# A change to a kernel

A Trainium2 kernel in raw Bass. Each change is traced through the code before it is run; then its result is given, and at the end why.

## The inputs

From the reference program:

~~~python
D_MODEL = 1024
BATCH = 1
SEQ = 512
DEPTH = 1
D_MIX = D_MODEL
HEAD_DIM = 64
RWKV_WIDTH = D_MIX // 2
SB_WIDTH = D_MIX - RWKV_WIDTH
RWKV_HEADS = RWKV_WIDTH // HEAD_DIM
SB_HEADS = SB_WIDTH // HEAD_DIM
DECAY_LORA = 64
ICLR_LORA = 64
SHIFT_COLS = 3 * RWKV_WIDTH + DECAY_LORA + ICLR_LORA
RWKV_COLS = SHIFT_COLS + RWKV_WIDTH
SB_COLS = 4 * SB_WIDTH
IN_COLS = RWKV_COLS + SB_COLS
Q_BLOCK = 128
NORM_EPS = 1e-6
GN_EPS = 64e-5
N_MIXERS = 4
CHUNK = 64
CONV_K = 5
PLE_DIM = 256
GDN_QK_HEADS = 8
GDN_V_HEADS = 16
GDN_HEAD_DIM = 128
GDN_KEY_WIDTH = GDN_QK_HEADS * GDN_HEAD_DIM
GDN_VAL_WIDTH = GDN_V_HEADS * GDN_HEAD_DIM
GDN_CONV_CH = 2 * GDN_KEY_WIDTH + GDN_VAL_WIDTH
GDN_IN = GDN_CONV_CH + GDN_VAL_WIDTH + 4 * GDN_V_HEADS
M2_D_INNER = 2 * D_MODEL
M2_HEAD_DIM = 64
M2_HEADS = M2_D_INNER // M2_HEAD_DIM
M2_GROUPS = 4
M2_HEADS_PER_GROUP = M2_HEADS // M2_GROUPS
M2_STATE = 128
M2_CONV_CH = M2_D_INNER + 2 * M2_GROUPS * M2_STATE
HG_EXPAND = 128
GLA_HEADS = 4
def setup_inputs(seed=0):
    out = dict(first_inputs(seed))
    for name, value in second_inputs(seed + 1).items():
        if name != "x":
            out[name + "_2"] = value
    return out
def setup_inputs(seed=0):
    import zlib
    import numpy as np
    out = dict(_drawn_inputs(seed))
    spreads = {}
    factors = {'decay_w2': 3.48,
     'k_k': 6.434,
     'k_a': 4.229,
     'rwkv_ln_w': 4.797,
     'rwkv_ln_b': 7.968,
     'sb_norm_g': 4.571,
     'gdn_norm_w_2': 5.218,
     'moe_b_group_2': 140.477,
     'moe_b_router_2': 18.805}
    for name, (base, spread) in spreads.items():
        noise = np.random.default_rng([zlib.crc32(name.encode()), seed]).standard_normal(out[name].shape)
        drawn = base * np.exp(spread * noise) if base else spread * noise
        out[name] = jnp.asarray(drawn.astype(out[name].dtype))
    for name, factor in factors.items():
        out[name] = (out[name] * factor).astype(out[name].dtype)
    return out
~~~

## The kernel

This version passes the check below. Parts that the changes do not touch are left out, as marked.

~~~python
from contextlib import ExitStack
import math
import numpy as np
import concourse.bass as bass
from concourse import mybir
F32 = mybir.dt.float32
BF16 = mybir.dt.bfloat16
U8 = mybir.dt.uint8
U32 = mybir.dt.uint32
I32 = mybir.dt.int32
ALU = mybir.AluOpType
ACT = mybir.ActivationFunctionType
X_AXIS = mybir.AxisListType.X
P = 128
SEQ, D = 512, 1024
NT = SEQ // P
ND = D // P
HD = 64
# ... lines 19 to 29 left out
NEXP, NGRP, EPG, HID = 32, 4, 8, 256
PLE = 256
LEVELS = 7
# ... lines 33 to 38 left out
        self.per = self.names.get("per iteration")
        self.owed = 0
    def step(self, name=None):
        self.k += 1
        if name is not None:
            self.names[name] = self.k
        n, self.owed = 1 + self.owed, 0
        return self.sem, self.unit * n
# ... lines 47 to 57 left out
    def at(self, name, i=None):
        if "steps" in self.names or "per iteration" in self.names:
            return self.sem, self.value(self.names[name], i)
        return self.sem, self.value(self.names.get(name, 1), i)
# ... lines 62 to 77 left out
def repeat(ap, n):
    return ap.unsqueeze(1).to_broadcast([ap.shape[0], n, ap.shape[1]])
def build(nc, a, out, book):
# ... lines 81 to 88 left out
    hT = sb("hT", [P, ND, SEQ])
    yT = sb("yT", [P, 2 * ND, SEQ])
    W = sb("W", [P, 2, 6 * D])
    ident = sb("ident", [P, P])
    ones = sb("ones", [P, P])
# ... lines 94 to 96 left out
    LT = sb("LT", [P, P])
# ... lines 98 to 109 left out
    ps = ctx.enter_context(nc.psum_tensor("ps", [P, 8, 512], F32))
    FIXED, FSLOTS = 4, P // 2
# ... lines 112 to 116 left out
    MAXIT = (MAXT + 1) // 2
    NTAB = 2 * MAXIT + 2
    NOROW = 4096
# ... lines 120 to 122 left out
    def take(*shape):
        n = math.prod(shape)
        ap = arena[:, cut[0]:cut[0] + n]
        cut[0] += n
        assert cut[0] <= arena.shape[1], cut[0]
        if len(shape) == 2:
            return ap.rearrange("p (a b) -> p a b", a=shape[0])
        if len(shape) == 3:
            return ap.rearrange("p (a b c) -> p a b c", a=shape[0], b=shape[1])
        if len(shape) == 4:
            return ap.rearrange("p (a b c d) -> p a b c d", a=shape[0], b=shape[1], c=shape[2])
        return ap
# ... lines 135 to 139 left out
    def rows(name):
# ... lines 141 to 181 left out
    def _(act):
        act.preload_act_table_set("natural_log_exp_and_others")
        act.dma_start(crow[0:ND, :], rows("c")).then_inc(c_in, 16)
        for name, at, n in PARAMS:
# ... lines 186 to 206 left out
        for k in range(ND):
            act.wait_ge(*su_pe.at(f"x^T {k}"))
            act.activation(hT[:, k, :], ps[:, (k + 2) % 8, :], ACT.Identity, scale=gs[:, k:k + 1],
                           bias=modc[:, k:k + 1]).then_inc(*su_act.step(f"h {k}"))
        su_act.close()
    @runs("gpsimd")
    def _(pool):
        def link(ins, name=None):
            ins.then_inc(*su_pool.step(name))
            pool.wait_ge(*su_pool.last())
# ... lines 217 to 238 left out
        for lv in range(LEVELS - 1):
            half = 1 << lv
# ... lines 241 to 304 left out
        def link(ins, name=None):
            ins.then_inc(*su_dve.step(name))
            dve.wait_ge(*su_dve.last())
# ... lines 308 to 329 left out
        link(dve.scalar_tensor_tensor(out=gs, in0=modc[:, 8:16], scalar=1.0, in1=par[:, PAR_G:PAR_G + 8],
                                      op0=ALU.add, op1=ALU.mult), "scales")
# ... lines 332 to 407 left out
        t, h, mm = bank // 2, bank % 2, None
# ... lines 409 to 420 left out
        for j, c0 in enumerate(wq_cols):
# ... lines 422 to 459 left out
    def _(pe):
# ... lines 461 to 495 left out
        def body(n, last):
# ... lines 497 to 522 left out
            def remainders(h):
                pe.wait_ge(*rw_dve.at(f"sb sp {h}", n))
                for j in range(NT):
                    o = OFF[j]
                    pe.matmul(ZP[h][:, o:o + WID[j]], NGE2[:], spl[h][:, o:o + WID[j]], start=False, stop=(j == NT - 1),
                              skip_group_check=True)
# ... lines 529 to 532 left out
                pe.matmul(ZP[h][:, OFF[1] + 2 * P:OFF[1] + 3 * P], NON[:], wt[:, h, 2 * P:3 * P], start=False, stop=True,
                          skip_group_check=True)
                pe.matmul(ZP[h][:, OFF[0] + 2 * P:OFF[0] + 4 * P], NON[:], wt[:, h, 0:2 * P], start=False, stop=True,
                          skip_group_check=True).then_inc(*rw_pe.step(f"sb R {h}"))
# ... lines 537 to 609 left out
            for lv in range(1, LEVELS):
                top, joined = lv == LEVELS - 1, lv == LEVELS - 2
# ... lines 612 to 676 left out
            for c in range(NT):
# ... lines 678 to 704 left out
                for part in range(2):
                    for h in range(2):
                        r = slice(h * HD, h * HD + HD)
                        of = tok[:, c, 2, r] if part else U[:, r]
                        mm = pe.matmul(ps[r, 7, cs], of, Q[:, h, c, 2 * part + 1, :], start=(c == 0 and part == 0), stop=(part == 1),
                                       skip_group_check=True)
# ... lines 711 to 731 left out
        def link(ins, name=None):
            ins.then_inc(*S.step(name))
            act.wait_ge(*S.last())
        after(act, SETUP[:2])
        S = lo_act
# ... lines 737 to 752 left out
        S = rw_act
# ... lines 754 to 861 left out
        def link(ins, name=None):
            ins.then_inc(*S.step(name))
            pool.wait_ge(*S.last())
        after(pool, SETUP)
        S = lo_pool
# ... lines 867 to 879 left out
        S = rw_pool
# ... lines 881 to 898 left out
    def _(dve):
        def link(ins, name=None):
            ins.then_inc(*S.step(name))
            dve.wait_ge(*S.last())
# ... lines 903 to 905 left out
        S = lo_dve
# ... lines 907 to 909 left out
        link(dve.scalar_tensor_tensor(out=lora, in0=lora, scalar=mu, in1=loraraw[:, 1:SEQ + 1], op0=ALU.mult, op1=ALU.add))
# ... lines 911 to 921 left out
        S = rw_dve
        rw_dve.credit(dve)
        def body(n, last):
# ... lines 925 to 992 left out
            def turned(lv):
                for h in range(2):
                    dve.wait_ge(*rw_dve.at(f"T {h} {lv - 1}", n))
                    if lv == LEVELS - 2:
                        dve.transpose(Tc[:, h, :, :].rearrange("p c t -> p (c t)"), TTc[:, h, :, :].rearrange("p c t -> p (c t)"))\
                           .then_inc(*rw_dve.step(f"turned {h} {lv}"))
                        continue
                    for to, of, g in ((slice(0, P), slice(0, P), 0), (HALF[0], HALF[1], 1), (HALF[1], HALF[0], 1)):
                        dve.transpose(Tc[to, h, 2 * g:2 * g + 2, :].rearrange("p c t -> p (c t)"),
                                      TTc[of, h, 2 * g:2 * g + 2, :].rearrange("p c t -> p (c t)")).then_inc(*rw_dve.step(f"turned {h} {lv}"))
# ... lines 1003 to 1098 left out
    def _(act):
        def keep_xT(t):
            act.wait_ge(*o1_pe.at(f"x^T {t}"))
            act.activation(hT[:, :, t * P:(t + 1) * P], ps[:, 2 * t:2 * t + 2, :].rearrange("p b (k c) -> p (b k) c", k=4), ACT.Copy)\
               .then_inc(*o1_act.step(f"hT {t}"))
# ... lines 1104 to 1121 left out
        def link(ins, name=None):
            ins.then_inc(*o1_dve.step(name))
            dve.wait_ge(*o1_dve.last())
# ... lines 1125 to 1187 left out
    gate_rows = nc.dram_tensor("gate_rows", (HD, SEQ), F32, kind="Internal").ap()
# ... lines 1189 to 1192 left out
    first = Stage(steps("first_head_products"), steps("first_head_vector"), steps("first_head_scalar"))
# ... lines 1194 to 1213 left out
    def _(sp):
        sp.wait_ge(*o1_pe.at("y 3 1"))
        qkv_cols = ((0, 0, P), (P, D, P), (2 * P, 2 * D, 2 * P))
        for dst, c0, each in qkv_cols:
# ... lines 1218 to 1226 left out
        for d in range(2):
            rows = gate_rows.flatten().rearrange("(a n) -> a n", a=1)[:, 48 * d * SEQ:(48 * d + 2) * SEQ]
            sp.dma_start(XD[:, 2 * d:2 * d + 2, :].rearrange("p b t -> p (b t)"), rows.to_broadcast([P, 2 * SEQ])).then_inc(gr_in.sem, 16)
        sp.wait_ge(*first.pe.at("projected"))
        for dst, c0, each in qkv_cols:
# ... lines 1232 to 1234 left out
        def gate_sums_in(n):
            for d in range(2):
                at = slice((48 * d + 2 * n) * SEQ, (48 * d + 2 * n + 2) * SEQ) if isinstance(n, int) else bass.ds(n * 2 * SEQ + 48 * SEQ * d, 2 * SEQ)
                rows = gate_rows.flatten().rearrange("(a n) -> a n", a=1)[:, at]
# ... lines 1239 to 1257 left out
    def _(pe):
# ... lines 1259 to 1261 left out
        def gate_sums():
# ... lines 1263 to 1271 left out
            mm.then_inc(*ab_pe.step("rows"))
            ab_pe.close()
        def project(s, j, half):
            k0 = PLACE[j]
            if half == 0:
# ... lines 1277 to 1281 left out
                if k0 < 2 and s.ago:
                    pe.wait_ge(*s.ago.act.at("v tokens", s.ago.i))
# ... lines 1284 to 1289 left out
        def z_part(s, t, ks=range(ND)):
            if t == 0 and ks[0] == 0:
                pe.wait_ge(*(gz_in.at("in", s.ago.i) if s.ago else (gz0_in, 16)))
                pe.wait_ge(*s.act.at("norm ln 0", s.i))
                pe.wait_ge(*s.act.at("norm ln 1", s.i))
            for k in ks:
                mm = pe.matmul(ps[:, 4 if t < 2 else 1, 256 * (t % 2):256 * (t % 2) + 256], hT[:, k, t * P:(t + 1) * P],
                               wz[:, k, :], start=(k == 0), stop=(k == ND - 1))
            if t % 2 and ks[-1] == ND - 1:
                mm.then_inc(*s.pe.step("z half" if t == 1 else "z"))
# ... lines 1300 to 1310 left out
        def solved(s, st):
            cc = blocks(st)
            if st == 0:
                pe.wait_ge(*s.ago.dve.at(f"T 1 {LEVELS - 1}", s.ago.i))
                pe.wait_ge(*s.ago.act.at("v tokens", s.ago.i))
                pe.wait_ge(*s.ago.act.at("k tokens", s.ago.i))
# ... lines 1317 to 1341 left out
        def norm(s, j):
# ... lines 1343 to 1345 left out
            if not s.ago:
                pe.wait_ge(*ab_act.at("rows"))
            pe.matmul(ps[:, 3 + PLACE[j], :], ones[:], ctmp[j], start=True, stop=True).then_inc(*s.pe.step(f"norm {j}"))
# ... lines 1349 to 1361 left out
        def v_tokens(s):
# ... lines 1363 to 1369 left out
            mm.then_inc(*s.pe.step("v tokens"))
        def k_tokens(s):
# ... lines 1372 to 1375 left out
            mm.then_inc(*s.pe.step("k tokens"))
# ... lines 1377 to 1387 left out
        def levels(s, scan):
            for lv in range(1, LEVELS):
                top, joined = lv == LEVELS - 1, lv == LEVELS - 2
                for st in range(3):
                    if st < 2:
# ... lines 1393 to 1411 left out
                        if top:
                            pe.wait_ge(*s.act.at(("k tokens", "v tokens")[g], s.i))
                            pe.nop().then_inc(admitted, 1)
                            for m in (0, 2, 1, 3, 4, 6, 5, 7):
                                q = HALF[m % 4 // 2]
                                mm = pe.matmul(small((4, 7)[g], m)[q, :], TTgc[q, g, m, :], ident[q, q], start=True, stop=True)
                            mm.then_inc(*s.pe.step(f"Tt {g} {lv}"))
                    if st == 0 and lv == 1:
                        z_part(s, 2, range(3))
                    if st == 0 and joined:
                        z_part(s, 3, range(2))
                    if st == 1 and top:
# ... lines 1424 to 1431 stand in the diff
                        if not top:
                            pe.wait_ge(*s.dve.at(f"turned {g} {lv}", s.i))
                        pe.nop().then_inc(admitted, 1)
                        for m in (0, 2, 1, 3, 4, 6, 5, 7):
                            if joined:
# ... lines 1437 to 1535 left out
    def _(act):
        def link(ins, S, name=None):
            ins.then_inc(*S.step(name))
            act.wait_ge(*S.last())
        after(act, OUT1)
        S = ab_act
# ... lines 1542 to 1551 left out
        def gate_sums():
            act.wait_ge(*ab_pe.at("rows"))
            for d in range(2):
                r = slice(32 * d, 32 * d + 32)
                act.activation(gcT[r, :], ps[r, 2 + d, :], ACT.Copy).then_inc(*S.step("rows"))
# ... lines 1557 to 1577 left out
        def decay(s, c):
# ... lines 1579 to 1582 left out
            for b in range(4):
                act.activation(at[:, b, :], at[:, b, :], ACT.Abs, bias=pcg[:, 0, c, b:b + 1]).then_inc(*s.act.step(f"abs {c}"))
# ... lines 1585 to 1631 left out
        def keep_y(s, e, ago):
            if ago and s.i == 0:
                return s.act.skip(f"ago y {e}")
            kind = "ago " if ago else ""
            act.wait_ge(*s.pe.at(f"{kind}o^T {e}", s.i))
            k = 2 * ((LOOPS if s.i is None else s.i) - (1 if ago else 0)) + e
            act.activation(yT[:, k, :], ps[:, 3 + e, :], ACT.Copy, scale=nw[:, 0:1]).then_inc(*s.act.step(f"{kind}y {e}"))
# ... lines 1639 to 1750 left out
    def _(dve):
        def link(ins, S, name=None):
            ins.then_inc(*S.step(name))
            dve.wait_ge(*S.last())
        after(dve, OUT1)
        S = ab_dve
# ... lines 1757 to 1779 left out
            link(dve.tensor_tensor(pre[:, 5, :, :], pre[:, 6, :, :], pre[:, 3, :, :], ALU.subtract), S, "sums")
# ... lines 1781 to 1794 left out
            link(dve.tensor_scalar(pcg[:, 0:3, :, :].rearrange("p q t (d e) -> p (q t d) e", d=2), src, 1.0, None, ALU.mult), s.dve, "columns")
# ... lines 1796 to 1896 left out
        def attention(s, c, of):
            dve.wait_ge(*of.act.at(f"D {c}", of.i))
            dve.wait_ge(*of.dve.at("qk masked", of.i))
            for d in range(2):
                dve.tensor_tensor(attnT[:, c, 2 * d:2 * d + 2, :], XD[:, 2 * d:2 * d + 2, c * P:c * P + P],
                                  repeat(qkm[:, c, d, :], 2), ALU.mult).then_inc(*s.dve.step(f"attention {c}"))
# ... lines 1903 to 1906 left out
        def put_blocks(s, g, lv):
# ... lines 1908 to 1910 left out
            if lv < LEVELS - 2:
                dve.wait_ge(*s.dve.at(f"T {g} {lv}", s.i))
                dve.transpose(Tgc[:, g, :, :].rearrange("p m t -> p (m t)"), TTgc[:, g, :, :].rearrange("p m t -> p (m t)"))\
                   .then_inc(*s.dve.step(f"turned {g} {lv + 1}"))
        k_, q_, v0, v1 = ORDER
        def first_level(s, g):
# ... lines 1917 to 1920 left out
            for q in HALF:
                dve.copy_predicated(Tgc[q, g, :, :].rearrange("p (c b) t -> p c b t", c=2), first_block[q, :, :].unsqueeze(1).to_broadcast([HD, 2, 4, HD]),
                                    Nn[q, 2 * g:2 * g + 2, :, q]).then_inc(*s.dve.step(f"turned {g} 1"))
            dve.wait_ge(*s.dve.at(f"turned {g} 1", s.i))
# ... lines 1925 to 2037 left out
    lng, lnb = take(2, D), take(2, D)
    stats = take(NT, 2, 6)
    mv = take(NT, 2)
# ... lines 2041 to 2047 stand in the diff
    e8, e8b, eq8, oh1, oh2 = [take(NT, EPG) for _ in range(5)]
    gmax, gsum4, v1, v2, dd, wa, wb = [take(NT) for _ in range(7)]
    pick = take(2, NT, NEXP)
    both = take(NT, NEXP)
    cnt, starts, held_by, key, pos, big, code = [take(NEXP) for _ in range(7)]
# ... lines 2053 to 2056 left out
    nf = take(1)
# ... lines 2058 to 2060 left out
    pkf, rkf = take(2 * NT, FIXED), take(2 * NT)
# ... lines 2062 to 2068 left out
    xg = yTall[:, 0:2 * D].rearrange("p (b d) -> p b d", b=2)
    xgT = yTall[:, 2 * D:4 * D].rearrange("p (b k t) -> p b k t", b=2, k=ND)
    yrow = yTall[:, 4 * D:6 * D].rearrange("p (b d) -> p b d", b=2)
    Ak = yTall[:, 6 * D:7 * D].rearrange("p (j r) -> p j r", j=2 * NT)
    Bk = yTall[:, 7 * D:7 * D + 2 * NT * NTAB].rearrange("p (j n) -> p j n", j=2 * NT)
# ... lines 2074 to 2076 left out
    idxu = sb("idxu", [P, NTAB], U32)
    idxf = sb("idxf", [P, 2], U32)
    etab = sb("etab", [1, 2 * NTAB], I32)
    nit = sb("nit", [1, 1], I32)
# ... lines 2081 to 2086 left out
    o2_pe, o2_dve, o2_act, o2_pool = steps("out2_products"), steps("out2_vector"), steps("out2_scalar"), steps("out2_pool")
    o2_in = [sem(f"out2_weights_in{s}") for s in range(3)]
    ln_in, rt_in, x2_out, p_in = sem("layernorm_in"), sem("router_in"), sem("x2_rows_out"), sem("p_in")
    KW = ND * HID
    NL = NGRP + NEXP
# ... lines 2092 to 2098 left out
    def weights(b, j, lane, of=piece):
# ... lines 2100 to 2106 left out
    def layernorm(dve, act_steps, S, t, which, name, eps, halves, parts=1):
        def link(ins, n=None):
            ins.then_inc(*S.step(n))
            dve.wait_ge(*S.last())
# ... lines 2111 to 2116 left out
        link(dve.scalar_tensor_tensor(out=xtok[:, t, :], in0=xtok[:, t, :], scalar=mv[:, t, 0:1], in1=lng[:, which, :],
                                      op0=ALU.subtract, op1=ALU.mult))
        dve.wait_ge(*act_steps.at(f"{name} rstd {t}"))
        for i in range(parts):
            cols = slice(D // parts * i, D // parts * (i + 1))
            dve.scalar_tensor_tensor(out=xtok[:, t, cols], in0=xtok[:, t, cols], scalar=lrs[:, t:t + 1], in1=lnb[:, which, cols],
                                     op0=ALU.mult, op1=ALU.add).then_inc(*S.step(f"{name} {t}" if i == parts - 1 else f"{name} {t} half"))
# ... lines 2124 to 2130 left out
    def _(sp):
# ... lines 2132 to 2134 left out
        def keep_rows(t):
            sp.wait_ge(*o2_dve.at(f"x2 {t}"))
# ... lines 2137 to 2139 left out
        for c in range(4):
# ... lines 2141 to 2145 left out
            if c == 3:
                sp.wait_ge(*o2_pe.at("y 0"))
            sp.dma_start(ring[c % 3], w_out2[:, 4 * c:4 * c + 4, :]).then_inc(o2_in[c % 3], 16)
        for w in range(2):
            for dst, name in ((lng, "ln_g_2"), (lnb, "ln_b_2")):
                sp.dma_start(dst[:, w, :], flat(name)[:, w * D:(w + 1) * D].to_broadcast([P, D])).then_inc(ln_in, 16)
# ... lines 2152 to 2158 stand in the diff
        fixed_load(1, 1)
        sp.wait_ge(*o2_pe.at("y 2"))
        fixed_load(1, 2)
        for t in range(NT - 1):
            keep_rows(t)
        sp.wait_ge(*o2_pe.at(f"h {NT - 1}"))
        fixed_load(1, 0)
        keep_rows(NT - 1)
        sp.wait_ge(*o2_pe.at("logits"))
        fixed_load(0, 0)
        sp.dma_start(ptok, a["p_2"][0, 0].rearrange("(t p) c -> p t c", p=P)).then_inc(p_in, 16)
    @runs("tensor")
    def _(pe):
        def turn_x2(t):
# ... lines 2173 to 2187 stand in the diff
            for t in range(NT):
                if c == 3 and t == NT - 1:
                    turn_x2(0)
                for h in range(2):
# ... lines 2192 to 2196 left out
                                       stop=(c == 3 and k == 3))
                    if c == 3:
                        mm.then_inc(*o2_pe.step(f"h {t}" if h else f"half {t}"))
            if c < 3:
# ... lines 2201 to 2217 stand in the diff
        pe.matmul(ps[:, 7, 0:NT * NEXP], LT[:], both.rearrange("p t e -> p (t e)"), start=False, stop=True, skip_group_check=True)\
          .then_inc(*o2_pe.step("ranks"))
        for k in range(2):
            pe.wait_ge(*o2_dve.at(f"fixed rows {k}"))
            for j in range(NT * k, NT * k + NT):
                mm = pe.matmul(ps[0:FSLOTS, 6, 0:FIXED], rows_a[:, j, :], rows_b[:, j, :], start=(j == 0), stop=(j == 2 * NT - 1))
        mm.then_inc(*o2_pe.step("fixed indices"))
        pe.wait_ge(*o2_dve.at("compared"))
        pe.matmul(ps[:, 5, 0:NEXP], ones[0:NEXP, :], cmpd[0:NEXP, :], start=True, stop=True).then_inc(*o2_pe.step("order"))
        pe.wait_ge(*o2_dve.at("table ends"))
        for lane in range(2):
            mm = pe.matmul(ps[0:1, 4, NTAB * lane:NTAB * lane + NTAB], etf[:, lane:lane + 1], ident[:, 0:NTAB], start=True, stop=True)
        mm.then_inc(*o2_pe.step("table"))
# ... lines 2231 to 2236 stand in the diff
        after(act, GDN)
        rsqrt_of(act, o2_dve, o2_act, 0, "x2")
        rsqrt_of(act, o2_dve, o2_act, 1, "x2")
        keep_xT(0)
        rsqrt_of(act, o2_dve, o2_act, 2, "x2")
        keep_xT(1)
        keep_xT(2)
# ... lines 2244 to 2256 stand in the diff
        act.activation(dd, dd, ACT.Exp).then_inc(*o2_act.step("exp experts"))
        o2_act.close()
    @runs("gpsimd")
    def _(pool):
        after(pool, GDN)
        for j in range(EPG):
            pool.memset(desc[:, j:j + 1], float(EPG - j)).then_inc(*o2_pool.step())
        pool.iota(iota, [[1, P]], base=0, channel_multiplier=0, allow_small_or_imprecise_dtypes=True).then_inc(*o2_pool.step())
        for at, base, step in ((64, 0, 24), (0, 8, 24), (32, 16, 24), (96, 96, 8)):
            pool.iota(slot_rank[:, at:at + 32].rearrange("p (e j) -> p e j", j=4), [[1, 8], [step, 4]], base=base, channel_multiplier=0,
                      allow_small_or_imprecise_dtypes=True).then_inc(*o2_pool.step())
        for at, base in ((0, 0), (32, 8)):
            pool.iota(slot_fixed[:, at:at + 32].rearrange("p (e j) -> p e j", j=4), [[1, 8], [16, 4]], base=base, channel_multiplier=0,
                      allow_small_or_imprecise_dtypes=True).then_inc(*o2_pool.step())
        pool.iota(tok8, [[P, 2 * NT]], base=-NOROW, channel_multiplier=1, allow_small_or_imprecise_dtypes=True).then_inc(*o2_pool.step())
# ... lines 2272 to 2274 left out
        pool.memset(held_by[:, 0:FIXED], float(FSLOTS)).then_inc(*o2_pool.step("constants"))
        pool.wait_ge(*o2_pe.at(f"h {NT - 1}"))
        pool.memset(xg, 0.0).then_inc(*o2_pool.step("token rows zeroed"))
        o2_pool.close()
    ex = {e: steps(f"experts_{n}") for e, n in (("pe", "products"), ("dve", "vector"), ("act", "scalar"), ("pool", "pool"))}
    ex0 = {e: steps(f"fixed_tiles_{n}") for e, n in (("pe", "products"), ("dve", "vector"), ("act", "scalar"), ("pool", "pool"))}
    ex_w = [[steps(f"experts_{n}_in{b}", 16) for b in range(2)] for n in KINDS]
    ex_g = [sem(f"experts_tokens_in{b}") for b in range(2)]
    ex_y = [sem(f"experts_rows_out{b}") for b in range(2)]
    fixed_g = [sem(f"fixed_tokens_in{b}") for b in range(2)]
# ... lines 2285 to 2288 left out
        S = of_tile("dve", i)
# ... lines 2290 to 2294 left out
        S = of_tile("dve", i)
# ... lines 2296 to 2300 left out
    def keep_y(dve, b, i):
        S = of_tile("dve", i)
        dve.wait_ge(*of_tile("pe", i).at(f"down {b}", i))
        if i is not None:
            dve.wait_ge(ex_y[b], 16 * (i + 1))
        for h in range(2):
            dve.tensor_copy(yrow[:, b, 512 * h:512 * h + 512], ps[:, 5 + h, :]).then_inc(*S.step(f"y {b}"))
    @runs("vector")
    def _(dve):
        def link(ins, name=None):
            ins.then_inc(*o2_dve.step(name))
            dve.wait_ge(*o2_dve.last())
# ... lines 2313 to 2320 left out
        for t in range(NT):
            def add_mixed(h):
                hs = slice(512 * h, 512 * h + 512)
                dve.wait_ge(*o2_pe.at(f"h {t}" if h else f"half {t}"))
# ... lines 2325 to 2332 stand in the diff
        def by_group(ap):
            return ap.rearrange("p t (g j) -> p t g j", g=NGRP)
        def over_experts(ap):
            return ap.unsqueeze(3).to_broadcast([P, NT, NGRP, EPG])
        def over_groups(ap):
            return ap.unsqueeze(2).to_broadcast([P, NT, NGRP, EPG])
        ROUND = 1.5 * 2.0 ** 23
        def nearest(out, x):
            link(dve.tensor_scalar(out, x, ROUND, ROUND, ALU.add, ALU.subtract))
        link(dve.tensor_reduce(gmax, gl, X_AXIS, ALU.max))
        link(dve.tensor_tensor(gex, gl, bcast(gmax, NGRP), ALU.subtract))
        link(dve.scalar_tensor_tensor(out=geq, in0=gex, scalar=0.0, in1=repeat(desc[:, 0:NGRP], NT), op0=ALU.is_equal, op1=ALU.mult),
             "shifted groups")
# ... lines 2346 to 2350 left out
        link(dve.scalar_tensor_tensor(out=e8b, in0=oh1, scalar=-1e30, in1=e8, op0=ALU.mult, op1=ALU.add))
        first_max(oh2, e8b, v2, eq8, EPG)
        link(dve.tensor_tensor(e8b, oh1, oh2, ALU.add))
        link(dve.tensor_tensor(by_group(both), over_experts(ohg), over_groups(e8b), ALU.mult), "picks")
        for k, oh in ((0, oh1), (1, oh2)):
            dve.tensor_tensor(by_group(pick[:, k, :, :]), over_experts(ohg), over_groups(oh), ALU.mult).then_inc(*o2_dve.step())
        dve.wait_ge(*o2_dve.last())
        pick8 = pick.rearrange("p k t e -> p (k t) e")
# ... lines 2359 to 2373 stand in the diff
        link(dve.tensor_tensor(cmpd[0:NEXP, :], key[0:NEXP, :], ident[0:NEXP, 0:NEXP], ALU.mult))
        link(dve.tensor_reduce(keyc[0:NEXP, :], cmpd[0:NEXP, :], X_AXIS, ALU.add))
        link(dve.tensor_scalar(cmpd[0:NEXP, :], key[0:NEXP, :], keyc[0:NEXP, 0:1], None, ALU.is_lt), "compared")
        dve.wait_ge(*o2_pe.at("fixed indices"))
        for lane in range(2):
            dve.tensor_scalar(idxf[FSLOTS * lane:FSLOTS * lane + FSLOTS, :], ps[0:FSLOTS, 6, lane:FIXED:2], float(NOROW), None, ALU.add)\
               .then_inc(*o2_dve.step("fixed tokens"))
        place = ps[:, 5, 0:NEXP]
        dve.wait_ge(*o2_pe.at("order"))
        link(dve.scalar_tensor_tensor(out=cm[:, 0, :], in0=place, scalar=float(BIG), in1=cnt, op0=ALU.is_lt, op1=ALU.mult))
        link(dve.tensor_tensor(cm[:, 1, :], cnt, cm[:, 0, :], ALU.subtract))
        for L, m in ((0, 96), (1, 32)):
            dve.tensor_scalar(tiles2[:, L, :], cm[:, L, :], (m - 1) / 2, 1.0 / m, ALU.add, ALU.mult).then_inc(*o2_dve.step())
        dve.wait_ge(*o2_dve.last())
        nearest(tiles2, tiles2)
        for L in range(2):
            dve.tensor_tensor_scan(ends2[:, L, :], ones[:, 0:NEXP], tiles2[:, L, :], 0.0, ALU.mult, ALU.add).then_inc(*o2_dve.step())
        dve.wait_ge(*o2_dve.last())
        link(dve.tensor_scalar(cmpt, ends2, pidx[:, 0:1], None, ALU.is_le))
# ... lines 2393 to 2399 stand in the diff
        link(dve.tensor_tensor(starts2, ends2, tiles2, ALU.subtract))
        link(dve.scalar_tensor_tensor(out=starts, in0=starts2[:, 0, :], scalar=1024.0, in1=starts2[:, 1, :], op0=ALU.add, op1=ALU.subtract))
        link(dve.tensor_tensor(starts, starts, big, ALU.mult))
        link(dve.tensor_tensor(code, starts, starts2[:, 1, :], ALU.add))
        for k in range(2):
            dve.tensor_tensor(picked[:, NT * k:NT * k + NT, :], pick[:, k, :, :], ranks, ALU.mult).then_inc(*o2_dve.step())
        dve.wait_ge(*o2_dve.last())
        link(dve.tensor_reduce(rk, picked, X_AXIS, ALU.add))
        link(dve.tensor_reduce(lim, pick8[:, :, 0:FIXED], X_AXIS, ALU.add))
        link(dve.scalar_tensor_tensor(out=rd, in0=lim, scalar=-float(FSLOTS), in1=rk, op0=ALU.mult, op1=ALU.add))
# ... lines 2410 to 2413 left out
        link(dve.scalar_tensor_tensor(out=st_, in0=ia, scalar=-1024.0, in1=st_, op0=ALU.mult, op1=ALU.add))
# ... lines 2415 to 2422 left out
        link(dve.tensor_tensor(pk_, rd, qk_, ALU.subtract))
        link(dve.tensor_scalar(ia, ia, -96.0, 96.0, ALU.mult, ALU.add))
        link(dve.tensor_tensor(pk_, pk_, ia, ALU.add))
        link(dve.tensor_tensor(Ak, repeat(slot_rank, 2 * NT), bcast(pk_, P), ALU.is_equal))
        link(dve.tensor_tensor(Bk, repeat(iota[:, 0:NTAB], 2 * NT), bcast(st_, NTAB), ALU.is_equal))
        link(dve.tensor_tensor(Bk, Bk, bcast(tok8, NTAB), ALU.mult), "rows")
# ... lines 2429 to 2436 stand in the diff
        link(dve.tensor_scalar(wb, dd, 1.0, ALPHA, ALU.add, ALU.mult))
# ... lines 2438 to 2445 stand in the diff
        ex0["dve"].close()
        n_it = iterations(dve)
        S = ex["dve"]
        with dve.Fori(0, n_it) as i:
            S.begin(i)
            for b in range(2):
                clamp(dve, b, i)
                hidden(dve, b, i)
# ... lines 2454 to 2460 stand in the diff
    @runs("sync")
    def _(sp):
        def expert(tile, lane):
# ... lines 2464 to 2469 stand in the diff
            for s in loads:
                s.begin(i)
            for b in range(2):
                e = [expert(2 * i + b, lane) for lane in range(2)]
                for j in range(3):
                    if (b, j) != (0, 0):
                        sp.wait_ge(*ex0["pe"].at(f"{KINDS[j]} {b}"))
# ... lines 2477 to 2482 left out
    def _(pool):
        def column(dst, src, S, made=None):
            pool.tensor_tensor(spare2[:, 0:1], ones[:, 0:1], ones[:, 0:1], ALU.mult).then_inc(*S.step())
# ... lines 2486 to 2489 left out
            pool.tensor_tensor(spare2[:, 1:2], ones[:, 0:1], ones[:, 0:1], ALU.mult).then_inc(*S.step())
# ... lines 2491 to 2500 left out
        S = ex0["pool"]
        pool.wait_ge(*o2_dve.at("fixed tokens"))
# ... lines 2503 to 2505 left out
        pool.wait_ge(*o2_dve.at("tokens"))
        pool.wait_ge(fixed_g[0], 16)
        pool.wait_ge(*ex0["pe"].at("first xg^T"))
        gather(0, idxu[:, 0:1], S, (ex_g[0], 16))
        pool.wait_ge(fixed_g[1], 16)
        pool.wait_ge(*ex0["pe"].at("xg^T 1"))
# ... lines 2512 to 2516 left out
        S = ex["pool"]
        S.credit(pool)
        with pool.Fori(0, n_it) as i:
            S.begin(i)
            for b in range(2):
                pool.wait_ge(*ex["pe"].at(f"xg^T {b}", i if b else i - 1))
                pool.wait_ge(*ex0["pe"].end())
                pool.wait_ge(*S.last())
                gather(b, idxu[:, bass.ds(2 * i + 2 + b, 1)], S, (ex_g[b], 16))
                pool.wait_ge(ex_y[b], 16 * (i + 1))
                scatter(b, idxu[:, bass.ds(2 * i + b, 1)], S, ex["dve"].at(f"y {b}", i), (ex_y[b], 16))
# ... lines 2528 to 2535 stand in the diff
            for k in range(ND):
                for c0, m, lane in groups:
                    mm = pe.matmul(ps[c0:c0 + m, 2 + j, 0:HID], xgT[:, b, k, c0:c0 + m], weights(b, j, lane, of)[:, k, :], start=(k == 0),
# ... lines 2539 to 2544 left out
        def down(b, groups):
            for h in range(2):
                for f in range(2):
                    for c0, m, lane in groups:
                        mm = pe.matmul(ps[c0:c0 + m, 5 + h, :], hgT[:, b, f, c0:c0 + m], weights(b, 2, lane)[:, f, 512 * h:512 * h + 512],
                                       start=(f == 0), stop=(f == 1))
            return mm
# ... lines 2552 to 2572 stand in the diff
            pe.wait_ge(*ex0["act"].at(f"h^T {b}"))
            pe.wait_ge(fixed_in[2][b], 32)
# ... lines 2575 to 2580 stand in the diff
        S = ex["pe"]
        with pe.Fori(0, n_it) as i:
            S.begin(i)
            for b in range(2):
                o, n = before(b, i)
                pe.wait_ge(*ex["act"].at(f"xg^T {b}", n))
                pe.wait_ge(*ex0["act"].end())
# ... lines 2588 to 2590 left out
                pe.wait_ge(ex_g[o], 16 * (i + 1 + b))
                turn(o).then_inc(*S.step(f"xg^T {o}"))
# ... lines 2593 to 2596 left out
                pe.wait_ge(*ex0["dve"].end())
# ... lines 2598 to 2601 left out
    def _(act):
        def turned(b, S, name):
            for c in range(2):
                act.activation(xgT[:, b, 4 * c:4 * c + 4, :].rearrange("p k t -> p (k t)"), ps[:, c, :], ACT.Copy).then_inc(*S.step(name))
# ... lines 2606 to 2609 left out
        def tile(b, i):
            S, o = of_tile("act", i), 1 - b
            act.wait_ge(*of_tile("dve", i).at(f"clamped {b}", i))
            sigmoid(b, S, f"sigmoid {b}")
            act.wait_ge(*of_tile("pe", i).at(f"h^T {b}", i))
# ... lines 2615 to 2622 stand in the diff
            tile(b, None)
        ex0["act"].close()
        n_it = iterations(act)
        S = ex["act"]
# ... lines 2627 to 2642 left out
    def _(pool):
# ... lines 2644 to 2646 left out
        for b in range(2):
            pool.wait_ge(ex_g[b], 16 * n_it + 16)
            pool.wait_ge(ex_y[b], 16 * n_it + 16)
        pool.tensor_tensor(spare2[:, 2:3], ones[:, 0:1], ones[:, 0:1], ALU.mult).then_inc(*co_pool.step("rows out"))
        co_pool.close()
    @runs("sync")
    def _(sp):
# ... lines 2654 to 2657 left out
        sp.wait_ge(*co_pool.at("rows out"))
# ... lines 2659 to 2662 left out
        for t, c0, n in PARTS:
            sp.wait_ge(*fin_dve.at(f"out {t} {c0}"))
            sp.dma_start(out[0, t * P:(t + 1) * P, c0:c0 + n], xtok[:, t, c0:c0 + n]).then_inc(stores, 16)
        sp.wait_ge(stores, 16 * len(PARTS))
    @runs("tensor")
    def _(pe):
# ... lines 2669 to 2684 left out
        def turn_x(t):
            pe.wait_ge(*fin_dve.at(f"x3 {t}" if t else "x3 0 half"))
            pe.wait_ge(*fin_act.at(f"xT {t - 1}" if t else f"proj {NT - 1}"))
            for k in range(ND):
                if t == 0 and k == ND // 2:
                    mm.then_inc(*fin_pe.step("x^T 0 half"))
# ... lines 2691 to 2695 left out
        for t in range(NT):
            b0 = 2 * (t % 3)
            pe.wait_ge(*fin_act.at(f"xT {t}" if t else "xT 0 half"))
            if t >= 3:
                pe.wait_ge(*fin_dve.at(f"clamped {t - 3} 0"))
            for h in range(2):
# ... lines 2702 to 2707 left out
                mm.then_inc(*fin_pe.step(f"gate {t}" if h else f"half {t}"))
# ... lines 2709 to 2712 left out
    def _(act):
        def link(ins, name=None):
            ins.then_inc(*fin_act.step(name))
            act.wait_ge(*fin_act.last())
# ... lines 2717 to 2719 left out
        act.activation(pT, ps[:, 0:2, :], ACT.Copy).then_inc(*fin_act.step("p^T"))
        for t in range(NT):
# ... lines 2722 to 2724 left out
            if t == 0:
                act.wait_ge(*co_pool.at("rows out"))
                for i in range(NT):
                    act.dma_start(yg[:, i, 1, :], yd[SEQ + i * P:SEQ + (i + 1) * P, :]).then_inc(co_in[i][1], 16)
        def keep_x(t):
            if t == 0:
                for i in range(2):
                    act.wait_ge(*fin_pe.at("x^T 0" if i else "x^T 0 half"))
                    act.activation(xT[:, 0, 4 * i:4 * i + 4, :].rearrange("p k c -> p (k c)"), ps[:, 6 + i, :], ACT.Copy)\
                       .then_inc(*fin_act.step("xT 0" if i else "xT 0 half"))
# ... lines 2735 to 2738 left out
        def sigmoid_x(t, c0, n):
            act.wait_ge(*fin_dve.at(f"clamped {t} {c0}"))
# ... lines 2741 to 2750 left out
        for t, c0, n in PARTS:
# ... lines 2752 to 2756 left out
    def _(dve):
        def link(ins, name=None):
            ins.then_inc(*fin_dve.step(name))
            dve.wait_ge(*fin_dve.last())
        def clamp_gate(t, c0, n):
# ... lines 2762 to 2764 left out
            dve.wait_ge(*fin_pe.at(f"gate {t}" if h1 == 2 else f"half {t}"))
            link(dve.tensor_scalar(s.rearrange("p (h c) -> p h c", h=h1 - h0), ps[:, b0 + h0:b0 + h1, :], -LNCLAMP, None, ALU.max),
                 f"clamped {t} {c0}")
        def add_gated(t, c0, n):
            s = sgate[:, t % 2, c0:c0 + n]
            dve.wait_ge(*fin_act.at(f"sigmoid {t} {c0}"))
# ... lines 2771 to 2831 left out
~~~

## The check

Each version is built for the chip and then run in the instruction-level simulator with its race detector on. The run must end, and the outputs must be finite and agree with the reference within bounds. A version can fail by a data race, a semaphore race, a deadlock, NaN or inf, wrong values, a read of memory that it has not written, or a refusal by the build. The simulator fills memory that was never written with NaN and refuses most reads of bytes that still belong to an earlier tile. The race detector takes semaphore waits and drains, with what follows from them, as order. Queue order serves between TensorE's matmuls and transposes, except in the row-tile case below; on another engine it does not order a compute instruction's write after an earlier compute instruction's read, whatever the distance. It also counts as data races, when nothing orders them, two engines on one PSUM bank and 32-partition quadrant, reads included; two matmuls from different row tiles of one tiling mode into one bank and quadrant; and two Pool instructions in which different Q7 cores both read or both write the same 16 partitions, the cores being counted from each operand's start partition. A wait on an engine's compute instruction covers its earlier compute instructions. Most reads of SBUF or PSUM bytes last written under another tensor's name are refused, padding included.

## Change 1, to the kernel above

~~~diff
--- before.py
+++ after.py
@@ -1424,8 +1424,8 @@
                         z_part(s, 3, range(6, ND))
                     if st:
                         g = st - 1
-                        if g == 1 and joined:
-                            z_part(s, 3, range(2, 6))
+                        if joined:
+                            z_part(s, 3, range(2 * g + 2, 2 * g + 4))
                         pe.wait_ge(*s.act.at(f"T {g} {lv}" if top else f"V {g} {lv}", s.i))
                         if scan and lv == 1 and g == 0:
                             pe.wait_ge(*s.act.at(f"qS {NT - 1}", s.i))
@@ -2041,7 +2041,8 @@
     lrs = take(NT)
     wr = take(ND, NGRP + NEXP)
     rbc = take(1)
-    lgT = take(NT, P)
+    brow = take(NGRP + NEXP)
+    lgT = take(2, P)
     desc = take(EPG)
     ohg, gex, geq = take(NT, NGRP), take(NT, NGRP), take(NT, NGRP)
     prod = take(NT * NGRP, EPG)
@@ -2152,7 +2153,9 @@
         for dst, name, c0, n in ((wr, "moe_w_group_2", 0, NGRP), (wr, "moe_w_router_2", NGRP, NEXP)):
             sp.dma_start(dst[:, :, c0:c0 + n], a[name][0].rearrange("(k p) n -> p k n", p=P)).then_inc(rt_in, 16)
         for name, c0, n in (("moe_b_group_2", 0, NGRP), ("moe_b_router_2", NGRP, NEXP)):
-            sp.dma_start(rbc[c0:c0 + n, :], a[name][0].rearrange("(n a) -> n a", a=1)).then_inc(rt_in, 16)
+            for half in (0, HD):
+                sp.dma_start(rbc[half + c0:half + c0 + n, :], a[name][0].rearrange("(n a) -> n a", a=1)).then_inc(rt_in, 16)
+            sp.dma_start(brow[0:1, c0:c0 + n], a[name]).then_inc(rt_in, 16)
         for j in range(1, 3):
             fixed_load(0, j)
         sp.wait_ge(*o2_pe.at("y 1"))
@@ -2173,15 +2176,28 @@
             pe.wait_ge(*o2_dve.at(f"x2 {t}"))
             for k in range(ND):
                 mm = pe.transpose(ps[:, 2 * t + k // 4, P * (k % 4):P * (k % 4) + P], xtok[:, t, k * P:(k + 1) * P], ident[:])
+                if k == ND // 2 - 1:
+                    mm.then_inc(*o2_pe.step(f"x^T {t} half"))
             mm.then_inc(*o2_pe.step(f"x^T {t}"))
-        def logits(t):
-            pe.wait_ge(*o2_act.at(f"hT {t}"))
+        def side(t):
+            return slice(HD * t, HD * t + NL)
+        def logits_of_two():
+            for t in range(2):
+                pe.wait_ge(*o2_act.at(f"hT {t}"))
             for k in range(ND):
-                mm = pe.matmul(ps[0:NL, 2 * t, 0:P], wr[:, k, :], hT[:, k, t * P:(t + 1) * P], start=(k == 0), stop=(k == ND - 1))
-            mm.then_inc(*o2_pe.step(f"logits {t}"))
+                for t in range(2):
+                    mm = pe.matmul(ps[side(t), 2 * t, 0:P], wr[:, k, :], hT[:, k, t * P:(t + 1) * P], start=(k == 0), stop=(k == ND - 1))
+                    if k == ND - 1:
+                        mm.then_inc(*o2_pe.step(f"logits {t}"))
+        def bias(t):
+            pe.matmul(ps[:, 1, NL * t:NL * t + NL], ones[0:1, :], brow[0:1, :], start=True, stop=False)
+        def logits(t, lo, hi):
+            for k in range(lo, hi):
+                mm = pe.matmul(ps[:, 1, NL * t:NL * t + NL], hT[:, k, t * P:(t + 1) * P], wr[:, k, :], start=False, stop=(k == ND - 1))
+            return mm
         def turn_logits(t):
             pe.wait_ge(*o2_act.at(f"logits {t}"))
-            return pe.transpose(ps[:, 1, NL * t:NL * t + NL], lgT[0:NL, t, :], ident[0:NL, 0:NL])
+            return pe.transpose(ps[:, 1, NL * t:NL * t + NL], lgT[side(t), t, :], ident[side(t), side(t)])
         after(pe, GDN)
         for c in range(4):
             pe.wait_ge(o2_in[c % 3], 16 * (c // 3 + 1))
@@ -2201,17 +2217,26 @@
                 mm.then_inc(*o2_pe.step(f"y {c}"))
         turn_x2(1)
         turn_x2(2)
-        pe.wait_ge(rt_in, 64)
-        logits(0)
-        logits(1)
+        pe.wait_ge(rt_in, 128)
+        logits_of_two()
+        bias(2)
+        pe.wait_ge(*o2_act.at("hT 2"))
+        logits(2, 0, ND // 2)
         turn_x2(NT - 1)
+        logits(2, ND // 2, ND)
         turn_logits(0)
-        logits(2)
         turn_logits(1)
-        logits(NT - 1)
-        turn_logits(2)
-        turn_logits(NT - 1).then_inc(*o2_pe.step("logits"))
+        bias(NT - 1)
+        pe.wait_ge(*o2_act.at(f"hT {NT - 1}"))
+        logits(NT - 1, 0, ND // 2)
+        pe.wait_ge(*o2_dve.at(f"hT {NT - 1}"))
+        logits(NT - 1, ND // 2, ND).then_inc(*o2_pe.step("logits"))
         pe.wait_ge(*o2_dve.at("picks"))
+        for t in range(NT - 1):
+            pe.matmul(ps[:, 3, (t + 1) * FIXED:NT * FIXED].rearrange("p (n e) -> p n e", e=FIXED), ones[:],
+                      repeat(both[:, t, 0:FIXED], NT - 1 - t), start=(t == 0), stop=False, skip_group_check=True)
+        pe.matmul(ps[:, 3, 0:NT * FIXED].rearrange("p (n e) -> p n e", e=FIXED), LT[:], both[:, :, 0:FIXED], start=False, stop=True,
+                  skip_group_check=True).then_inc(*o2_pe.step("fixed ranks"))
         for t in range(NT):
             pe.matmul(ps[:, 7, (t + 1) * NEXP:(NT + 1) * NEXP].rearrange("p (n e) -> p n e", e=NEXP), ones[:], repeat(both[:, t, :], NT - t),
                       start=(t == 0), stop=False, skip_group_check=True)
@@ -2231,6 +2256,11 @@
     @runs("scalar")
     def _(act):
         def keep_xT(t):
+            if t == NT - 1:
+                act.wait_ge(*o2_pe.at(f"x^T {t} half"))
+                act.activation(hT[:, 0:ND // 2, t * P:(t + 1) * P], ps[:, 2 * t, :].rearrange("p (k c) -> p k c", k=4), ACT.Copy)\
+                   .then_inc(*o2_act.step(f"hT {t}"))
+                return
             act.wait_ge(*o2_pe.at(f"x^T {t}"))
             act.activation(hT[:, :, t * P:(t + 1) * P], ps[:, 2 * t:2 * t + 2, :].rearrange("p b (k c) -> p (b k) c", k=4), ACT.Copy)\
                .then_inc(*o2_act.step(f"hT {t}"))
@@ -2244,13 +2274,12 @@
         rsqrt_of(act, o2_dve, o2_act, 3, "x2")
         def keep_logits(t):
             act.wait_ge(*o2_pe.at(f"logits {t}"))
-            act.activation(lgT[0:NL, t, :], ps[0:NL, 2 * t, 0:P], ACT.Identity, bias=rbc[0:NL, 0:1]).then_inc(*o2_act.step(f"logits {t}"))
-        act.wait_ge(rt_in, 64)
+            side = slice(HD * t, HD * t + NL)
+            act.activation(lgT[side, t, :], ps[side, 2 * t, 0:P], ACT.Identity, bias=rbc[side, 0:1]).then_inc(*o2_act.step(f"logits {t}"))
+        act.wait_ge(rt_in, 128)
         keep_logits(0)
         keep_logits(1)
-        keep_xT(3)
-        keep_logits(2)
-        keep_logits(3)
+        keep_xT(NT - 1)
         act.wait_ge(*o2_dve.at("shifted groups"))
         act.activation(gex, gex, ACT.Exp).then_inc(*o2_act.step("exp groups"))
         act.wait_ge(*o2_dve.at("v2 - v1"))
@@ -2325,8 +2354,11 @@
                 link(dve.scalar_tensor_tensor(out=xtok[:, t, hs], in0=xtok[:, t, hs], scalar=ALPHA, in1=ps[:, 2 * t + h, :],
                                               op0=ALU.mult, op1=ALU.add))
             layernorm(dve, o2_act, o2_dve, t, 0, "x2", LN_EPS, add_mixed)
+        dve.wait_ge(*o2_pe.at(f"x^T {NT - 1}"))
+        dve.tensor_copy(hT[:, ND // 2:ND, (NT - 1) * P:NT * P], ps[:, 2 * NT - 1, :].rearrange("p (k c) -> p k c", k=4))\
+           .then_inc(*o2_dve.step(f"hT {NT - 1}"))
         dve.wait_ge(*o2_pe.at("logits"))
-        dve.wait_ge(rt_in, 64)
+        dve.wait_ge(rt_in, 128)
         dve.wait_ge(*o2_pool.at("constants"))
         lg = ps[:, 1, 0:NT * (NGRP + NEXP)].rearrange("p (t c) -> p t c", t=NT)
         gl, el = lg[:, :, 0:NGRP], lg[:, :, NGRP:NGRP + NEXP]
@@ -2359,15 +2391,17 @@
         link(dve.tensor_tensor(rows_b, pick8[:, :, 0:FIXED], bcast(tok8, FIXED), ALU.mult))
         link(dve.tensor_tensor(dd, v2, v1, ALU.subtract), "v2 - v1")
         ranks = ps[:, 7, 0:NT * NEXP].rearrange("p (t e) -> p t e", t=NT)
-        dve.wait_ge(*o2_pe.at("ranks"))
+        dve.wait_ge(*o2_pe.at("fixed ranks"))
+        fixed_ranks = ps[:, 3, 0:NT * FIXED].rearrange("p (t e) -> p t e", t=NT)
         for k in range(2):
-            dve.tensor_tensor(pkf[:, NT * k:NT * k + NT, :], pick[:, k, :, 0:FIXED], ranks[:, :, 0:FIXED], ALU.mult).then_inc(*o2_dve.step())
+            dve.tensor_tensor(pkf[:, NT * k:NT * k + NT, :], pick[:, k, :, 0:FIXED], fixed_ranks, ALU.mult).then_inc(*o2_dve.step())
         dve.wait_ge(*o2_dve.last())
         link(dve.tensor_reduce(rkf, pkf, X_AXIS, ALU.add))
         for k in range(2):
             js = slice(NT * k, NT * k + NT)
             dve.tensor_tensor(rows_a[:, js, :], repeat(slot_fixed, NT), bcast(rkf[:, js], FSLOTS), ALU.is_equal)\
                .then_inc(*o2_dve.step(f"fixed rows {k}"))
+        dve.wait_ge(*o2_pe.at("ranks"))
         link(dve.tensor_tensor(cnt, ps[:, 7, NT * NEXP:(NT + 1) * NEXP], held_by, ALU.subtract))
         link(dve.tensor_scalar(cnt, cnt, 0.0, None, ALU.max))
         link(dve.scalar_tensor_tensor(out=key, in0=cnt, scalar=float(NEXP), in1=iota[:, 0:NEXP], op0=ALU.mult, op1=ALU.subtract))
@@ -2393,7 +2427,7 @@
         link(dve.tensor_reduce(etf, cmpt, X_AXIS, ALU.add), "table ends")
         link(dve.tensor_tensor(nf[0:1, :], ends2[0:1, 0, NEXP - 1:NEXP], ends2[0:1, 1, NEXP - 1:NEXP], ALU.max))
         link(dve.tensor_scalar(nf[0:1, :], nf[0:1, :], 0.5, 0.25, ALU.mult, ALU.add))
-        nearest(nit[:], nf[0:1, :])
+        link(dve.tensor_scalar(nit[:], nf[0:1, :], ROUND, ROUND, ALU.add, ALU.subtract), "iterations")
         dve.wait_ge(*o2_pe.at("table"))
         link(dve.tensor_scalar(etab[:], ps[0:1, 4, 0:2 * NTAB], float(NEXP - 1), None, ALU.min), "tables")
         link(dve.tensor_scalar(big, place, float(BIG), None, ALU.is_lt))
@@ -2429,8 +2463,6 @@
         ex["dve"].credit(dve)
         clamp(dve, 0, None)
         hidden(dve, 0, None)
-        dve.wait_ge(*ex0["pe"].at("indices"))
-        link(dve.tensor_scalar(idxu[:], ps[:, 7, 0:NTAB], float(NOROW), None, ALU.add), "tokens")
         dve.wait_ge(*o2_act.at("exp groups"))
         link(dve.tensor_reduce(gsum4, gex, X_AXIS, ALU.add))
         dve.wait_ge(*o2_act.at("exp experts"))
@@ -2438,8 +2470,10 @@
         link(dve.tensor_tensor(wb, wb, gsum4, ALU.mult))
         link(dve.reciprocal(wa, wb))
         link(dve.tensor_tensor(wb, wa, dd, ALU.mult))
+        keep_y(dve, 0, None)
+        dve.wait_ge(*ex0["pe"].at("indices"))
+        link(dve.tensor_scalar(idxu[:], ps[:, 7, 0:NTAB], float(NOROW), None, ALU.add), "tokens")
         o2_dve.close()
-        keep_y(dve, 0, None)
         clamp(dve, 1, None)
         hidden(dve, 1, None)
         keep_y(dve, 1, None)
@@ -2454,7 +2488,7 @@
                 keep_y(dve, b, i)
             S.close()
     def iterations(eng):
-        eng.wait_ge(*o2_dve.at("tables"))
+        eng.wait_ge(*o2_dve.at("iterations"))
         return eng.value_load(nit[0:1, 0:1], min_val=1, max_val=MAXIT)
     def before(b, i):
         return 1 - b, (i if b else i - 1)
@@ -2464,6 +2498,7 @@
             at = tile + lane * NTAB
             return sp.value_load(etab[0:1, bass.ds(at, 1)], min_val=0, max_val=NEXP - 1)
         n_it = iterations(sp)
+        sp.wait_ge(*o2_dve.at("tables"))
         for s in loads:
             s.credit(sp)
         with sp.Fori(0, n_it) as i:
@@ -2528,8 +2563,10 @@
             S.close()
     @runs("tensor")
     def _(pe):
-        def turn(b):
+        def turn(b, half=None):
             for k in range(ND):
+                if half and k == ND // 2:
+                    mm.then_inc(*half)
                 mm = pe.transpose(ps[:, k // 4, P * (k % 4):P * (k % 4) + P], xg[:, b, :].rearrange("p (c k) -> p k c", k=ND)[:, k, :], ident[:])
             return mm
         def projection(b, j, groups, of=piece):
@@ -2552,21 +2589,14 @@
         ex["pe"].credit(pe)
         S = ex0["pe"]
         pe.wait_ge(fixed_g[0], 16)
-        turn(0).then_inc(*S.step("first xg^T"))
+        turn(0, S.step("first xg^T half")).then_inc(*S.step("first xg^T"))
         for b in range(2):
             o = 1 - b
             pe.wait_ge(*ex0["act"].at("xg^T 1" if b else "first xg^T"))
             for j in range(2):
                 pe.wait_ge(fixed_in[j][b], 32)
                 projection(b, j, FIXED_GROUPS, fixed_piece).then_inc(*S.step(f"{KINDS[j]} {b}"))
-            if b == 0:
-                pe.wait_ge(*o2_dve.at("rows"))
-                for j in range(2 * NT):
-                    mm = pe.matmul(ps[:, 7, 0:NTAB], Ak[:, j, :], Bk[:, j, :], start=(j == 0), stop=(j == 2 * NT - 1))
-                mm.then_inc(*S.step("indices"))
-                pe.wait_ge(fixed_g[1], 16)
-            else:
-                pe.wait_ge(ex_g[0], 16)
+            pe.wait_ge(*((ex_g[0], 16) if b else (fixed_g[1], 16)))
             turn(o).then_inc(*S.step(f"xg^T {o}"))
             pe.wait_ge(*ex0["dve"].at(f"hidden {b}"))
             turn_hidden(b).then_inc(*S.step(f"h^T {b}"))
@@ -2575,6 +2605,11 @@
             if b:
                 pe.wait_ge(*ex0["dve"].at("y 0"))
             down(b, FIXED_GROUPS).then_inc(*S.step(f"down {b}"))
+            if b == 0:
+                pe.wait_ge(*o2_dve.at("rows"))
+                for j in range(2 * NT):
+                    mm = pe.matmul(ps[:, 7, 0:NTAB], Ak[:, j, :], Bk[:, j, :], start=(j == 0), stop=(j == 2 * NT - 1))
+                mm.then_inc(*S.step("indices"))
         S.close()
         o2_pe.close()
         n_it = iterations(pe)
@@ -2615,8 +2650,9 @@
             act.activation(hgT[:, b, :, :].rearrange("p f t -> p (f t)"), ps[:, 4, 0:2 * P], ACT.Copy).then_inc(*S.step(f"h^T {b}"))
             turned(o, S, f"xg^T {o}")
         ex["act"].credit(act)
-        act.wait_ge(*ex0["pe"].at("first xg^T"))
-        turned(0, ex0["act"], "first xg^T")
+        for c in range(2):
+            act.wait_ge(*ex0["pe"].at("first xg^T" if c else "first xg^T half"))
+            act.activation(xgT[:, 0, 4 * c:4 * c + 4, :].rearrange("p k t -> p (k t)"), ps[:, c, :], ACT.Copy).then_inc(*ex0["act"].step("first xg^T"))
         act.wait_ge(*ex0["pe"].at("gate 0"))
         act.dma_start(wpp, a["pe_w_proj_2"][0].rearrange("(k p) n -> p k n", p=P)).then_inc(fin_p_in, 16)
         for b in range(2):
~~~

### Trace

1. Hunks in order.
- a. `z_part(s, 3, ...)` at the joined level: k 2..5 split into (2,3) for g=0 and (4,5) for g=1; bank 1.
- b. New `brow` (36 columns); `lgT` becomes [P,2,P].
- c. `rbc` loaded at partitions 0..35 and 64..99, `brow` on partition 0; eight DMAs on `rt_in`.
- d. Step "x^T t half"; `logits_of_two` into banks 0 and 2; `bias` and `logits` token-major into bank 1; `turn_logits` uses `side(t)`.
- e. New TensorE order; "fixed ranks" in bank 3.
- f. ScalarE `keep_xT(3)` copies bank 6 only; `keep_logits` for t=0,1 only.
- g. VectorE copies bank 7 into `hT`; reads `fixed_ranks`; "ranks" wait moved down.
- h. Step "iterations"; SP waits "tables" separately.
- i. "indices" matmuls and the `idxu` write moved after `down 0` and `keep_y(0)`.
- j. First `turn(0)` signals a half; ScalarE copies banks 0 and 1 separately.

2. Hunk a. For t=3 the order at the joined level is st=0: k 0,1; st=1: g=0, `range(2,4)`; st=2: g=1, `range(4,6)`; top level st=1: k 6,7. Each k comes once, in order; `start` at k=0, `stop` and the step at k=7. The matmuls between are left out. The group was already open across that span from k=0 to k=7, so the split opens no new window.

3. `rt_in`. Two weight loads, 2×2 `rbc` loads and 2 `brow` loads make 8×16 = 128. TensorE, ScalarE and VectorE all wait for 128, the full count. `a[name][0]` was rearranged as one dimension n, so `a[name]` is [1,n], matching `brow[0:1, c0:c0+n]` with n=4 and 32. All 36 columns are written before `bias(2)`. The arena loses 256 columns and gains 36.

4. `logits_of_two`. t=0 writes `ps[0:36, 0, 0:128]`, t=1 writes `ps[64:100, 2, 0:128]`. The banks differ, so neither start flag clears the other. Both take operands from partition 0 with K=128; output starts 0 and 64 are legal column positions. Waits "hT 0" and "hT 1" cover ScalarE's reads of banks 0..3. `keep_logits(1)` has `lgT`, `ps` and `rbc` all at 64..99, and `rbc[64:100]` is loaded (64..67, 68..99).

5. Bank 1, written-bits. The Trainium skill, "PSUM — Partial Sum Buffer", states that a start matmul clears the bits, not the data, of the whole bank on the quadrants it writes. Sequence: `bias(2)` start, columns 72..107; `logits(2, 0..3)` add; `turn_x2(3)` writes banks 6,7 only; `logits(2, 4..7)` add and stop. `turn_logits(0)` and `(1)` then write columns 0..35 and 36..71, after group 2 is closed. `bias(3)` starts at 108..143, clears bits, leaves data; eight `logits(3)` matmuls add. Could an open group lose its bits? No start falls in bank 1 inside either group. Sum = bias + hT^T·wr, token-major, the layout `lg` expects.

6. Bank 1, row tiles. Four writers follow each other on TensorE:
- `logits(2, 7)`: K=128, M=128, full array.
- `turn_logits(0)`: input `lgT[0:36, 0, :]`, identity `ident[0:36, 0:36]`; K=36 from partition 0, output 128 partitions.
- `turn_logits(1)`: input `lgT[64:100, 1, :]`, identity `ident[64:100, 64:100]`; K=36 from partition 64, output 128 partitions.
- `bias(3)`: K=1 from partition 0.
The Trainium skill, "TensorE: Matmul & The Clock Gate", states that the row position follows where the operands start in SBUF and that a transpose is a matmul. So `turn_logits(0)` is row tile 0 and `turn_logits(1)` row tile 64, of equal shape and hence one tiling mode, both writing bank 1 on all four quadrants. In the passing version every `turn_logits` started at partition 0; the second row tile is new.

7. Is anything ordering the two transposes? `turn_logits(0)` carries no increment: its result is dropped at the call. Between them stands only `pe.wait_ge(*o2_act.at("logits 1"))`. That step comes from `keep_logits(1)`, which waits on `o2_pe` "logits 1", the last matmul of `logits_of_two`, issued well before `turn_logits(0)`. The wait therefore says nothing about the first transpose having finished. Queue order is excluded across row tiles by the check, and disjoint columns (0..35, 36..71) do not help, the rule going by bank and quadrant. The same PSUM page states that different row tiles must not access one bank at once and that software must synchronise them. No printed line closes this; it holds on every schedule.

8. `bias(2)` and `bias(3)` with K=1 sit at row 0 and have another shape than the K=36 transposes. `bias(3)` follows `turn_logits(1)` without a wait on it; whether their modes count as one is not settled by the printed lines, and it would come after step 7's pair in any case.

9. Banks 6 and 7 for t=3. ScalarE waits "x^T 3 half" (k=3) and reads bank 6 while TensorE writes k=4..7 into bank 7. VectorE waits "x^T 3" and reads bank 7. They write `hT[:, 0:4]` and `hT[:, 4:8]`, disjoint. `logits(3, 0..3)` waits ScalarE's "hT 3", `logits(3, 4..7)` waits VectorE's. VectorE's write over `hT` follows "x^T 3", which covers the earlier TensorE reads. Later bank 6 and 7 writes follow "picks", which follows "logits" and so both copies.

10. "fixed ranks". t=0 starts at columns 4..15, t=1 adds 8..15, t=2 adds 12..15; the `LT` matmul overwrites 0..3, whose bits are clear, and adds on 4..15. That is the exclusive prefix. VectorE reads bank 3 while TensorE writes bank 7, and waits "ranks" before `cnt` reads bank 7. Bank 3's last reader, `keep_xT(1)`, is covered by "hT 1".

11. "iterations". `nit` is loaded after that step; SP alone loads `etab` in the printed lines and now waits "tables" itself.

12. Moved indices. TensorE b=0: `turn(1)` waits `fixed_g[1]`; "hidden 0" from VectorE; `down 0`; "rows"; "indices". VectorE: "rows", clamp, hidden, `keep_y(0)` waits "down 0", then "indices", "tokens". Pool waits "tokens" and gathers to `ex_g[0]`, needed by TensorE only at b=1. The lines that raise `fixed_g[1]` are left out and stand before the "tokens" wait. No cycle appears. Bank 7's readers precede "rows". `Ak`, `Bk` at 6D.. are apart from `yrow` at 4D..6D.

13. Hunk j. `S.step("first xg^T half")` is evaluated as an argument before the outer step, so it has the lower value; it is attached to k=3, the last write of bank 0. ScalarE reads bank 0 while k=4..7 go to bank 1, then waits the full step.

14. Weighing. Counts, shapes and accumulation close, and no printed operand invites refusal. The one open fault is step 7: two transposes from row tiles 0 and 64 into bank 1 with no wait on the first. It is independent of timing, so the race detector should report a PSUM data race at `turn_logits(1)`.

Verdict before the run: it fails with a data race (chance of passing: 14 in 100).

### Result

The version failed with a data race.

~~~text
PsumBankConflict: PSUM bank conflict (core 0): PE WRITE(ps) and the earlier PE WRITE(ps) both use PSUM bank 1, partitions 0-31, and nothing orders them: the earlier instruction is PE instruction #6116 and engine PE is only synchronized with PE instructions through #6098. PSUM collision: two Tensor Engine matmuls from different row tiles (stationary operands at SBUF partitions 0 and 64, tiling mode 64x128) write the same PSUM bank quadrant (partitions 0-127 and 0-127) without ordering. The PE array runs different row tiles of one tiling mode concurrently; on trn2 this is NRT error 1004 (PSUM_COLLISION) at 4 or more fp32 columns per matmul and silently wrong sums at 1-2 columns.
Prior Instruction I-7151 :  PE Matmult wait:S[out2_scalar]>=12 out=[dt.float32@ps_set+512:[[4096, 128], [1, 36]]] in=[dt.float32@ident_set:[[128, 36], [1, 36]], dt.float32@arena_set+16769:[[20480, 36], [1, 128]]] start_tensor_calc=True stop_tensor_calc=True is_transpose=True tile_size=(64, 128) tile_position=(0, 0) 
Current Instruction I-7153 :  PE Matmult wait:S[out2_scalar]>=13 out=[dt.float32@ps_set+548:[[4096, 128], [1, 36]]] in=[dt.float32@ident_set+8256:[[128, 36], [1, 36]], dt.float32@arena_set+1327617:[[20480, 36], [1, 128]]] start_tensor_calc=True stop_tensor_calc=True is_transpose=True tile_size=(64, 128) tile_position=(64, 0) 
~~~

## Trying a fix

Step 7 found this. Instruction I-7151 is `turn_logits(0)`, tile (0, 0), and I-7153 is `turn_logits(1)`, tile (64, 0), both in bank 1. PE is synchronized only through #6098, before #6116. The repair tried is to make the second transpose wait for the first's own completion.

~~~diff
--- before.py
+++ after.py
@@ -2225,5 +2225,6 @@
         turn_x2(NT - 1)
         logits(2, ND // 2, ND)
-        turn_logits(0)
+        turn_logits(0).then_inc(*o2_pe.step("logits 0 turned"))
+        pe.wait_ge(*o2_pe.last())
         turn_logits(1)
         bias(NT - 1)
~~~

The first transpose now raises a step of its own and TensorE waits for it before the second, so bank 1 passes between the row tiles in order. The increment precedes the wait, so no cycle arises, and named counts shift together. `bias(3)` with K=1 has another shape than the K=36 transposes and probably another tiling mode. Faults hidden behind this stop, in the rank order or the moved indices, remain the main risk. Chance of passing: 80 in 100.

The patched version passed the check.

The run confirms that a wait on the first transpose's own completion closes the bank conflict in the simulator; the patched version was not run on a chip. The patch cures the fault and keeps the whole change. It adds one wait on TensorE between the two transposes, which also holds the TensorE work queued after it. `bias(NT - 1)` still follows `turn_logits(1)` by queue order alone, which the check accepts.

## Why change 1 failed

The rule comes from the check and from the Trainium skill, "PSUM — Partial Sum Buffer": different row tiles of one tiling mode must not write one bank and quadrant at the same time, and software has to order them. In the earlier kernel every `turn_logits` read `lgT[0:NL, t, :]`, one row tile, so queue order protected the same calls.

A chip would likely be harmed too: that page reports error 1004 at 4 or more fp32 columns per matmul, and each transpose writes more than that. Not run on a chip.

The trace in hindsight. Steps 6 and 7 decided it, with the right pair and cause; the message confirms the single tiling mode that step 6 inferred from equal shapes. Step 8 left `bias(3)` after `turn_logits(1)` open: the patched version keeps that sequence without a wait and the check accepts it, likely because the K=1 matmul has another tiling mode; this settles nothing about the chip. Step 2 rested on left-out matmuls between the `z_part` calls. Step 12 took it that the left-out lines raising `fixed_g[1]` stand before the "tokens" wait. For the simulator, the pass of the patched version bears out together the counts, the accumulation order and the absence of deadlock argued in steps 2 to 5 and 9 to 13; no run tested those hunks one by one.

To carry over. When a change moves the SBUF operands of a matmul or transpose to another start partition, or its output to another bank, list the other TensorE writes into the same PSUM bank and quadrant; between two from different row tiles of the same tiling mode there must be a wait that covers the earlier one's completion or an explicit drain, even with disjoint columns. The wait may be on the earlier instruction or on a compute instruction that TensorE issued after it.
